# A change to a kernel

A Trainium2 kernel in raw Bass for eight cores. Each change is traced through the code before it is run; then its result is given, and at the end why.

## The inputs

From the reference program:

~~~python
D_MODEL = 1024
BATCH = 4
SEQ = 4096
DEPTH = 1
MEM_LEN = 256
POOL_WINDOWS = (2, 4, 8, 16)
POOL_GROUPS = 4
POOL_GROUP_DIM = D_MODEL // 8
POOL_WIDTH = POOL_GROUPS * POOL_GROUP_DIM
RET_HEADS = 4
RET_QK_DIM = D_MODEL // 8
RET_V_DIM = D_MODEL // 4
RET_QK_WIDTH = RET_HEADS * RET_QK_DIM
RET_V_WIDTH = RET_HEADS * RET_V_DIM
RET_CHUNK = 128
ROPE_BASE = 10000.0
XA_HEADS = 4
XA_HEAD_DIM = D_MODEL // 8
XA_WIDTH = XA_HEADS * XA_HEAD_DIM
N_BRANCHES = 3
IN_WIDTHS = (POOL_WIDTH, RET_QK_WIDTH, RET_QK_WIDTH, RET_V_WIDTH, RET_V_WIDTH, XA_WIDTH, N_BRANCHES * D_MODEL)
N_GROUPS = 4
EXPERTS_PER_GROUP = 8
TOP_K = 2
D_EXPERT = D_MODEL // 4
LN_EPS = 1e-5
ALPHA = (2.0 * DEPTH) ** 0.25
BETA = (8.0 * DEPTH) ** -0.25
kernel_name = 'hybrid_pool_retention_memory_hmoe'
~~~

The reference program's inputs, by name, type and shape, before any split over the cores:

~~~text
x: float32 [4, 4096, 1024]
mem: float32 [4, 256, 1024]
positions: int32 [4, 4096]
w_in: float32 [1, 1024, 7168]
w_pool_grp: float32 [1, 4, 128, 128]
pool_scale: float32 [1, 512]
ret_gn_w: float32 [1, 4, 256]
w_mem_kv: float32 [1, 1024, 1024]
w_br_pool: float32 [1, 512, 1024]
w_br_ret: float32 [1, 1024, 1024]
w_br_xa: float32 [1, 512, 1024]
w_out: float32 [1, 1024, 1024]
ln1_w: float32 [1, 1024]
ln1_b: float32 [1, 1024]
w_grp_router: float32 [1, 1024, 4]
b_grp_router: float32 [1, 4]
w_exp_router: float32 [1, 1024, 32]
b_exp_router: float32 [1, 32]
w_exp_gate: float32 [1, 4, 8, 1024, 256]
w_exp_up: float32 [1, 4, 8, 1024, 256]
w_exp_down: float32 [1, 4, 8, 256, 1024]
ln2_w: float32 [1, 1024]
ln2_b: float32 [1, 1024]
~~~

## The kernel

This version passes the check below. Parts that the changes do not touch are left out, as marked.

~~~python
from contextlib import ExitStack
import numpy as np
import concourse.bass as bass
import concourse.mybir as mybir
from concourse.bass_utils import run_bass_kernel_spmd
F32 = mybir.dt.float32
BF16 = mybir.dt.bfloat16
I32 = mybir.dt.int32
ALU = mybir.AluOpType
AF = mybir.ActivationFunctionType
AX = mybir.AxisListType
D = 1024
SEQ = 4096
T = 2048
NT = 16
# ... lines 16 to 21 left out
ALPHA = 2.0 ** 0.25
# ... lines 23 to 32 left out
def build_program():
# ... lines 34 to 36 left out
    x_own = din("x_own", [T, D])
# ... lines 38 to 65 left out
    with ExitStack() as es:
        def sb(name, shape, dt):
            return es.enter_context(nc.sbuf_tensor(name, list(shape), dt))
        def sem(name):
            return es.enter_context(nc.semaphore("s_" + name))
        A = sb("A", [128, 8, T], BF16)
        M = sb("M", [128, 8, T], BF16)
        ACC = sb("ACC", [128, NT, D], F32)
        RING = sb("RING", [128, NSLOT * 4096], BF16)
        ring = [RING[:, i * 4096:(i + 1) * 4096] for i in range(NSLOT)]
        UN = sb("UN", [128, 3072], F32)
        lnw = sb("lnw", [128, D], F32)
        lnb = sb("lnb", [128, D], F32)
# ... lines 79 to 116 left out
        S = h4(lnw[:])
        S_bf = [h4(lnb[:, i * 512:(i + 1) * 512].bitcast(BF16)) for i in range(2)]
        gnw = [x1Tlo[:].rearrange("p k c -> p (k c)").bitcast(F32), gates[:].rearrange("p t e -> p (t e)")[:, 0:512]]
        accb = ACC[:].rearrange("p t d -> p (t d)")
# ... lines 121 to 132 left out
        PB = [es.enter_context(nc.psum_tensor(f"pb{i}", [128, 1024], F32)) for i in range(4)]
        def bank(i):
            return PB[i // 2][:, (i % 2) * 512:(i % 2) * 512 + 512]
# ... lines 136 to 142 left out
        place_ap.append(UN[:, 0:2048].bitcast(BF16))
        tab_own = UN[:].rearrange("p (t c) -> p t c", t=NT)
# ... lines 145 to 148 left out
        wgrp_f = lnw[:, 0:512].rearrange("p (g d) -> p g d", g=4)
        wr32 = lnw[:, 512:800].rearrange("p (k n) -> p k n", k=8)
        wr_hif = lnb[:, 0:288].rearrange("p (k n) -> p k n", k=8)
# ... lines 152 to 162 left out
        exp_place = [RING[:, 6144:12288], RING[:, 18432:24576], Mb[:, 8192:14336], RING[:, 12288:18432], UN[:].bitcast(BF16), RING[:, 0:6144]]
# ... lines 164 to 213 left out
        s_ub, s_tail, s_ps, s_step, s_grp, s_yp, s_pool = sem("ub"), sem("tail"), sem("pooled"), sem("pstep"), sem("grp"), sem("yp"), sem("pool")
        s_mem, s_KmT, s_Vm, s_xqT, s_se, s_mx, s_ex = sem("mem"), sem("KmT"), sem("Vm"), sem("xqT"), sem("scores"), sem("max"), sem("exp_")
        s_rs, s_pn, s_pt, s_pT, s_pv, s_yx = sem("rs"), sem("pn"), sem("pt"), sem("pT"), sem("pv"), sem("yx")
        s_lnw, s_xo, s_x1d = sem("lnwb"), [sem(f"xo_yl{i}") for i in range(4)], [sem(f"x1d_out{i}") for i in range(4)]
        s_res, s_nmean, s_sq, s_s1, s_r1, s_nmr = sem("res"), sem("nmean"), sem("sq"), sem("s1"), sem("r1"), sem("nmr")
        s_nrm, s_lw, s_x1, s_hib, s_lob = sem("nrm"), sem("lw"), sem("x1"), sem("hib"), sem("lob")
# ... lines 220 to 225 left out
        s_yl = s_xo[0:3]
# ... lines 227 to 237 left out
        def act_table(e, which):
            e.wait_ge(s_tabd, 5 * which + 5)
            e.activation(out=tabs[1 - which][:, :, 0:128], in_=tmpA, func=AF.Sin, scale=float(-2.0 * np.pi)).then_inc(s_tab, 1)
            e.wait_ge(s_tab, 2 * which + 1)
            e.copy(out=tabs[1 - which][:, :, 128:192], in_=tabs[1 - which][:, :, 0:64]).then_inc(s_tab, 1)
        def dve_table(e, which, part):
# ... lines 244 to 248 left out
            if part == 1:
                e.tensor_scalar(out=tmpA[:, :, 64:128], in0=tmpA[:, :, 0:64], scalar1=0.25, scalar2=None, op0=ALU.add).then_inc(s_tabd, 1)
            elif part == 2:
                e.tensor_copy(out=tmpI, in_=tmpA).then_inc(s_tabd, 1)
            elif part == 3:
# ... lines 254 to 256 left out
        def dve_consts(e):
            e.memset(onesb[:], 1.0)
            e.memset(epsT[:, 0:1], LN_EPS)
            e.memset(epsA, LN_EPS / ALPHA ** 2)
# ... lines 261 to 335 left out
        def act_kd(e, t):
            e.wait_ge(s_kr, t + 1)
            for h in range(4):
                ins = e.activation(out=kd[:, t, h * 128:(h + 1) * 128], in_=pt12[t % 2][:, h, :], func=AF.Identity,
                                   scale=kdp[:, 4 * t + h:4 * t + h + 1])
# ... lines 341 to 363 left out
        def dve_prev_rot(e, t):
# ... lines 365 to 379 left out
            e.tensor_tensor(out=t12[:, :, 64:128], in0=pt34[:, :, 0:64], in1=pt34[:, :, 64:128], op=ALU.add).then_inc(s_kr, 1)
# ... lines 381 to 412 left out
        kqps, yps, vps = PB[0], h4(PB[1][:]), h4(PB[2][:])
# ... lines 414 to 420 left out
        def pe_two(e, t, pr, names, ready):
            for hf in range(2):
# ... lines 423 to 425 left out
                for k in range(8):
                    ins = e.matmul(PB[pr][:, hf * 512:(hf + 1) * 512], lhsT=xT[:, k, t * 128:(t + 1) * 128], rhs=wv[:, k, :],
# ... lines 428 to 485 left out
        def act_vd(e, t):
# ... lines 487 to 489 left out
            for h in range(4):
                ins = e.activation(out=vd[t % 2][:, h, :], in_=vps[:, h, :], func=AF.Identity, scale=kdec[:, h:h + 1])
            ins.then_inc(s_vd, 1)
        def act_yn(e, t):
# ... lines 494 to 496 left out
            for h in range(4):
                ins = e.activation(out=h4(yn)[:, h, :], in_=yps[:, h, :], func=AF.Identity, scale=rstd[:, h:h + 1], bias=nm[:, h:h + 1])
# ... lines 499 to 502 left out
        def act_own(e):
            act_S0(e)
            act_vd(e, 0)
            for t in range(NT):
# ... lines 507 to 519 left out
                e.activation(out=sg, in_=PB[0][:], func=AF.Silu).then_inc(s_sg, 1)
            act_Z(e, NT - 2)
            act_yn(e, NT - 1)
        def dve_rot(e, t):
            src = h8(PB[0][:])
# ... lines 525 to 540 left out
            e.tensor_tensor(out=qk[:, :, 64:128], in0=t34[:, :, 0:64], in1=t34[:, :, 64:128], op=ALU.add).then_inc(s_qkr, 1)
        def dve_norm(e, t):
# ... lines 543 to 553 left out
            e.tensor_tensor(out=ve, in0=mv[:, :, 1], in1=eps2, op=ALU.add).then_inc(s_nm, 1)
# ... lines 555 to 570 left out
        def dve_own(e):
# ... lines 572 to 574 left out
            for t in range(NT):
                if t > 0:
                    dve_norm(e, t - 1)
                if t + 1 < NT:
# ... lines 579 to 581 left out
                    for h in range(4):
                        ins = e.scalar_tensor_tensor(out=S[:, h, :], in0=S[:, h, :], scalar=GAMC[h], in1=vps[:, h, :], op0=ALU.mult, op1=ALU.add)
# ... lines 584 to 613 left out
        memT = UN[:, 0:1024].bitcast(BF16).rearrange("p (k m) -> p k m", k=8)
        KmT = UN[:, 1024:1536].bitcast(BF16).rearrange("p (h m) -> p h m", h=4)
        Vm = UN[:, 1536:2048].bitcast(BF16).rearrange("p (c n) -> p c n", c=2)
        sig1 = [UN[:, 2048 + i * 512:2560 + i * 512] for i in range(2)]
# ... lines 618 to 660 left out
        xqT = [h4(t_[:].bitcast(BF16)) for t_ in (lnw, lnb)]
        P = [h4(acc_f32(XA0, 1024)), h4(UN[:, 0:1024])]
        Pn = [acc_bf16(XA0 + 4096, 1024), UN[:, 2048:2560].bitcast(BF16)]
        pT = [acc_bf16(XA0 + 6144, 1024).rearrange("p (q s) -> p q s", q=8), UN[:, 2560:3072].bitcast(BF16).rearrange("p (q s) -> p q s", q=8)]
# ... lines 665 to 671 left out
        scps = h4(PB[1][:])
# ... lines 673 to 750 left out
        def pe_grp(e, i):
            e.wait_ge(s_ps, i + 1)
            if i > 0:
                e.wait_ge(s_yp, i)
# ... lines 755 to 782 left out
        def act_xq(e, n):
# ... lines 784 to 787 left out
            e.activation(out=xqT[g % 2][:, h, :], in_=bank(n % 2), func=AF.Copy, scale=XSC).then_inc(s_xqT, 1)
        def act_exp(e, i):
# ... lines 790 to 792 left out
            for h in range(4):
                ins = e.activation(out=P[i % 2][:, h, :], in_=scps[:, h, :], func=AF.Exp, bias=nmx[i % 2][:, h:h + 1], accum_out=sums[i % 2][:, h:h + 1])
# ... lines 795 to 800 left out
        def act_pool(e, i):
            gi, g = i // NG, i % NG
            e.wait_ge(s_u, i + 2)
            if i > 0:
                e.wait_ge(s_ps, i)
# ... lines 806 to 810 left out
        def act_tail(e, i):
            if i % NG < NG - 1:
                e.wait_ge(s_step, i + 1)
                e.wait_ge(s_ps, i + 1)
                e.copy(out=ub[0][:, 0:16], in_=ub[0][:, UW - 16:UW]).then_inc(s_tail, 1)
        def act_yp(e, i):
            gi, g = i // NG, i % NG
            e.wait_ge(s_grp, i + 1)
            e.activation(out=YP[:, gi, g * 512:(g + 1) * 512], in_=bank(7), func=AF.Identity, scale=pscale[:, gi:gi + 1]).then_inc(s_yp, 1)
# ... lines 820 to 865 left out
        def dve_pool(e, i):
            gi, g = i // NG, i % NG
            e.wait_ge(s_ub, i + 1)
            if i > 0:
                e.wait_ge(s_ps, i)
            cur = 0
            for s_ in range(gi + 1):
                sh = 1 << s_
                nxt = 1 if cur != 1 else 2
                ins = e.tensor_tensor(out=ub[nxt][:, sh:UW], in0=ub[cur][:, sh:UW], in1=ub[cur][:, 0:UW - sh], op=ALU.add)
# ... lines 876 to 878 left out
                cur = nxt
            ins.then_inc(s_step, 1)
            e.wait_ge(s_step, i + 1)
            if i > 0:
                e.wait_ge(s_grp, i)
            ins = e.scalar_tensor_tensor(out=pooled, in0=ub[cur][:, 16:UW], scalar=float(1.0 / WINS[gi]), in1=ub[0][:, 16:UW],
                                         op0=ALU.mult, op1=ALU.subtract)
            if g == 0:
                ins.then_inc(s_pool, 1)
                e.wait_ge(s_pool, own())
                e.tensor_tensor(out=ub[cur][:, 16:32], in0=ub[cur][:, 16:32], in1=invcnt[:, gi, :], op=ALU.mult).then_inc(s_pool, 1)
                e.wait_ge(s_pool, own())
                ins = e.tensor_tensor(out=pooled[:, 0:16], in0=ub[cur][:, 16:32], in1=ub[0][:, 16:32], op=ALU.subtract)
            ins.then_inc(s_ps, 1)
        def dve_xa(e):
            e.wait_ge(s_yn, NT)
            for i in range(18):
                if i < 16:
                    dve_max(e, i)
                if 1 <= i <= 16:
                    dve_pool(e, i - 1)
                if i < 16:
                    dve_rs(e, i)
                if i >= 2:
                    dve_pT(e, i - 2)
        sig = [acc_f32(XA0 + i * 2048, 512) for i in range(4)]
        tm = [acc_bf16(XA0 + 8192 + i * 1024, 512) for i in range(4)]
        def pe_gate02(e, n):
            it, br = n // 2, n % 2
            j, g = it // 4, it % 4
            gn = (("gt0a", "gt0b"), ("gt2a", "gt2b"))[br][it // 16]
            if it % 16 == 0:
                e.wait_ge(*landed(gn))
            if n >= 4:
                e.wait_ge(s_sig, n - 3)
            for k in range(8):
                ins = e.matmul(bank(n % 4), lhsT=w8(gn)[:, k, (j % 4) * 128:(j % 4) * 128 + 128], rhs=xT[:, k, g * 512:(g + 1) * 512],
                               start=(k == 0), stop=(k == 7))
            ins.then_inc(s_gt02, 1)
        def pe_merge02(e):
            e.wait_ge(s_yx, 16)
            e.wait_ge(s_yp, 16)
            e.wait_ge(*landed("wbp"))
            e.wait_ge(*landed("wbx"))
            for n in range(64):
                it, br = n // 2, n % 2
                j, g = it // 4, it % 4
                if n >= 4:
                    pe_gate02(e, n)
                    e.wait_ge(s_mm, n - 3)
                for k in range(4):
                    ins = e.matmul(bank(4 + n % 4), lhsT=w4(("wbp", "wbx")[br])[:, k, j * 128:(j + 1) * 128],
                                   rhs=(YP, YX)[br][:, k, g * 512:(g + 1) * 512], start=(k == 0), stop=(k == 3))
                ins.then_inc(s_br02, 1)
        def act_merge02(e):
            e.wait_ge(s_pn, 16)
            e.wait_ge(s_pt, 16)
            for n in range(64):
                e.wait_ge(s_gt02, n + 1)
                if n >= 4:
                    e.wait_ge(s_mm, n - 3)
                e.activation(out=sig[n % 4], in_=bank(n % 4), func=AF.Sigmoid).then_inc(s_sig, 1)
        def dve_merge02(e):
            e.wait_ge(s_yp, 16)
            e.wait_ge(s_ps, 16)
            for it in range(32):
                j, g = it // 4, it % 4
                cols = slice(g * 512, (g + 1) * 512)
                for br in range(2):
                    n = 2 * it + br
                    e.wait_ge(s_br02, n + 1)
                    e.wait_ge(s_sig, n + 1)
                    if it >= 2:
                        e.wait_ge((s_Ma, s_M)[br], it - 1)
                    e.tensor_tensor(out=tm[n % 4], in0=bank(4 + n % 4), in1=sig[n % 4], op=ALU.mult).then_inc(s_mm, 1)
                for br in range(2):
                    n = 2 * it + br
                    e.wait_ge(s_mm, n + 1)
                    if br == 1:
                        e.wait_ge(s_Ma, it + 1)
# ... lines 959 to 969 stand in the diff
        def logits(t):
            return bank(6 + t % 2)[:, 0:36]
# ... lines 972 to 994 stand in the diff
        def pe_out(e):
            e.wait_ge(*landed("wo0"))
            e.wait_ge(*landed("wo1"))
            e.wait_ge(s_mm, 64)
            e.wait_ge(s_M, 32)
            for s in range(NT + 4):
                if s < NT:
                    if s >= 2:
                        e.wait_ge(s_res, s - 1)
                    for hf in range(2):
                        for k in range(8):
                            ins = e.matmul(PB[s % 2][:, hf * 512:(hf + 1) * 512], lhsT=M[:, k, s * 128:(s + 1) * 128], rhs=wv_out[hf][:, k, :],
                                           start=(k == 0), stop=(k == 7))
                    ins.then_inc(s_ao, 1)
                t = s - 3
                if 0 <= t < NT:
                    e.wait_ge(s_hib, t + 1)
                    if t > 0:
                        e.wait_ge(s_x1T, t)
                    for k in range(8):
                        ins = e.transpose(out=tph[:, k, :], in_=hib[t % 4][:, k * 128:(k + 1) * 128], identity=identb[:])
                    ins.then_inc(s_tph, 1)
                    e.wait_ge(s_lob, t + 1)
                    if t > 0:
                        e.wait_ge(s_xlo, t)
                    for k in range(8):
                        ins = e.transpose(out=tpl[:, k, :], in_=lob[t % 2][:, k * 128:(k + 1) * 128], identity=identb[:])
                    ins.then_inc(s_tpl, 1)
                t = s - 4
                if t >= 0:
                    e.wait_ge(s_x1T, t + 1)
                    e.wait_ge(s_xlo, t + 1)
                    if t >= 2:
                        e.wait_ge(s_gate, t - 1)
                    for k in range(8):
                        e.matmul(logits(t), lhsT=x1T[t % 2][:, k, :], rhs=wr_hi[:, k, :], start=(k == 0), stop=False)
                        e.matmul(logits(t), lhsT=x1Tl[t % 2][:, k, :], rhs=wr_hi[:, k, :], start=False, stop=False)
                        ins = e.matmul(logits(t), lhsT=x1T[t % 2][:, k, :], rhs=wr_lo[:, k, :], start=False, stop=(k == 7))
                    ins.then_inc(s_rt, 1)
        def act_out(e):
            for s in range(NT + 3):
# ... lines 1036 to 1042 stand in the diff
                if t >= 0:
                    e.wait_ge(s_tph, t + 1)
                    if t >= 2:
                        e.wait_ge(s_rt, t - 1)
# ... lines 1047 to 1053 stand in the diff
                    if t >= 4:
                        e.wait_ge(s_tph, t - 3)
                        e.wait_ge(s_lob, t - 3)
                        e.wait_ge(s_x1d[t % 4], 16 * (t // 4))
                    e.copy(out=hib[t % 4], in_=ACC[:, t, :]).then_inc(s_hib, 1)
        def dve_out(e):
            for s in range(NT + 5):
                if s < NT:
# ... lines 1062 to 1068 stand in the diff
                t = s - 1
                if 0 <= t < NT:
# ... lines 1071 to 1077 stand in the diff
                    if t >= 2:
                        e.wait_ge(s_rt, t - 1)
                    e.tensor_copy(out=x1Tl[t % 2], in_=tpl).then_inc(s_xlo, 1)
                t = s - 5
                if t >= 0:
                    e.wait_ge(s_rt, t + 1)
                    e.tensor_tensor(out=gates[:, t, :], in0=logits(t), in1=br32[:], op=ALU.add).then_inc(s_gate, 1)
                if s < NT:
                    e.wait_ge(s_s1, s + 1)
                    e.reciprocal(out=r1, in_=s1).then_inc(s_r1, 1)
                    e.wait_ge(s_r1, s + 1)
                    e.tensor_scalar(out=nmr, in0=nmean, scalar1=r1, scalar2=None, op0=ALU.mult).then_inc(s_nmr, 1)
# ... lines 1090 to 1096 stand in the diff
                if t >= 2:
                    e.wait_ge(s_tpl, t - 1)
                e.tensor_tensor(out=lob[t % 2], in0=ACC[:, t, :], in1=hib[t % 4], op=ALU.subtract).then_inc(s_lob, 1)
        un = lambda o, n: UN[:, o:o + n]
        g3 = lambda o, n: un(o, NT * n).rearrange("p (t e) -> p t e", t=NT)
        bc3 = lambda a, n: a.unsqueeze(2).broadcast_to([128, NT, n])
        row3 = lambda a, n: a.unsqueeze(1).broadcast_to([128, NT, n])
        gmax, gsum, pgrp, gidx, m1, m2, i1, i2, e2 = [un(i * 16, 16) for i in range(9)]
        Lgs, oh, ge, tg = [g3(144 + i * 64, 4) for i in range(4)]
        sel, sel2, eq1, eq2, mk1, mk2 = [g3(400 + i * 128, 8) for i in range(6)]
        cntf, nbf, pfa, pfb, exf, Dv = [un(1168 + i * 32, 32) for i in range(6)]
        cnti = un(1360, 32).bitcast(I32)
        ecmp = un(1392, NDYN * 32).rearrange("p (j e) -> p j e", j=NDYN)
        edyn = un(2384, NDYN)
        pos, posi_, coli, ri, colf, rf = [un(2416 + i * 32, 32) for i in range(6)]
        posi_, coli, ri = [a_.bitcast(I32) for a_ in (posi_, coli, ri)]
        lst, ldd, ldst = [un(2608 + i * 64, NCOL) for i in range(3)]
        w1 = wk[:, 0:16]
        w2 = wk[:, 16:32]
        MK = m_bf16(0, 1024).rearrange("p (k t e) -> p k t e", k=2, t=NT)
        MM = m_bf16(2048, 512).rearrange("p (t e) -> p t e", t=NT)
        ga = m_f32(4096, 512).rearrange("p (t e) -> p t e", t=NT)
        gb = m_f32(6144, 512).rearrange("p (t e) -> p t e", t=NT)
        POS = m_f32(8192, 512).rearrange("p (t e) -> p t e", t=NT)
        PSEL = m_f32(10240, 1024).rearrange("p (k t e) -> p k t e", k=2, t=NT)
        E4M = m_f32(14336, 512)
        OR = m_bf16(16384, 32 * 128).rearrange("p (j r) -> p j r", j=32)
        OC = Ab[:, 8192:8192 + 32 * 2 * NCOL].rearrange("p (j c) -> p j c", j=32)
        NXG = 8
        XG = [Ab[:, i * 1024:(i + 1) * 1024] for i in range(NXG)]
        XGT = [Ab[:, 8192 + i * 1024:8192 + (i + 1) * 1024].rearrange("p (k s) -> p k s", k=8) for i in range(2)]
        sa = [Ab[:, 10240 + i * 512:10240 + (i + 1) * 512].bitcast(F32) for i in range(2)]
        hb = [Ab[:, 11264 + i * 256:11264 + (i + 1) * 256] for i in range(2)]
        hT = [Ab[:, 11776 + i * 256:11776 + (i + 1) * 256].rearrange("p (c s) -> p c s", c=2) for i in range(2)]
        yb = [m_f32(i * 4096, 1024) for i in range(4)] + [Ab[:, 12288 + i * 2048:12288 + (i + 1) * 2048].bitcast(F32) for i in range(2)]
        E4 = gates[:, :, 4:36].rearrange("p t (g e) -> p t g e", g=4)
        E4Mg = E4M.rearrange("p (t g e) -> p t g e", t=NT, g=4)
        E4Me = E4M.rearrange("p (t g e) -> p t e g", t=NT, g=4)
        io4 = row3(i4m, 4)
        io8 = row3(i8m, 8)
        rkps = bank(0)
        rk3 = rkps.rearrange("p (t e) -> p t e", t=NT)
        cps = bank(1)[:, 0:32]
        lps = bank(2)[:, 0:2 * NCOL]
        n_sort, n_cols = [0], []
        def step():
            n_sort[0] += 1
            return n_sort[0]
        def dve_sort(e):
            e.wait_ge(s_gate, NT)
            e.tensor_reduce(out=gmax, in_=Lg, axis=AX.X, op=ALU.max).then_inc(s_sort, 1)
            e.wait_ge(s_sort, step())
            e.tensor_tensor(out=Lgs, in0=Lg, in1=bc3(gmax, 4), op=ALU.subtract).then_inc(s_sort, 1)
            e.wait_ge(s_sort, step())
            e.scalar_tensor_tensor(out=tg, in0=Lgs, scalar=0.0, in1=io4, op0=ALU.is_equal, op1=ALU.mult).then_inc(s_sort, 1)
            e.wait_ge(s_sort, step())
            e.tensor_reduce(out=gidx, in_=tg, axis=AX.X, op=ALU.min).then_inc(s_sort, 1)
            e.wait_ge(s_sort, step())
            e.tensor_tensor(out=oh, in0=io4, in1=bc3(gidx, 4), op=ALU.is_equal).then_inc(s_sort, 1)
            e.wait_ge(s_sort, step())
            e.tensor_tensor(out=E4Mg, in0=E4, in1=oh.unsqueeze(3).broadcast_to([128, NT, 4, 8]), op=ALU.mult).then_inc(s_sort, 1)
            e.wait_ge(s_sort, step())
            e.tensor_reduce(out=sel, in_=E4Me, axis=AX.X, op=ALU.add).then_inc(s_sort, 1)
            e.wait_ge(s_sort, step())
            for src, m, eq, ii, mk in ((sel, m1, eq1, i1, mk1), (sel2, m2, eq2, i2, mk2)):
                if src is sel2:
                    e.scalar_tensor_tensor(out=sel2, in0=mk1, scalar=-1.0e30, in1=sel, op0=ALU.mult, op1=ALU.add).then_inc(s_sort, 1)
                    e.wait_ge(s_sort, step())
                e.tensor_reduce(out=m, in_=src, axis=AX.X, op=ALU.max).then_inc(s_sort, 1)
                e.wait_ge(s_sort, step())
                e.tensor_tensor(out=eq, in0=src, in1=bc3(m, 8), op=ALU.is_equal).then_inc(s_sort, 1)
                e.wait_ge(s_sort, step())
                e.tensor_tensor(out=eq, in0=eq, in1=io8, op=ALU.mult).then_inc(s_sort, 1)
                e.wait_ge(s_sort, step())
                e.tensor_reduce(out=ii, in_=eq, axis=AX.X, op=ALU.min).then_inc(s_sort, 1)
                e.wait_ge(s_sort, step())
                e.tensor_tensor(out=mk, in0=io8, in1=bc3(ii, 8), op=ALU.is_equal).then_inc(s_sort, 1)
                e.wait_ge(s_sort, step())
            ohb = oh.unsqueeze(3).broadcast_to([128, NT, 4, 8])
            for k, mk in ((0, mk1), (1, mk2)):
# ... lines 1177 to 1180 left out
            e.tensor_tensor(out=MM, in0=MK[:, 0], in1=MK[:, 1], op=ALU.add).then_inc(s_mk, 1)
            e.wait_ge(s_cnt, 1)
            e.tensor_scalar(out=cntf, in0=cps, scalar1=-128.0, scalar2=0.0, op0=ALU.add, op1=ALU.max).then_inc(s_sort, 1)
            e.wait_ge(s_sort, step())
            e.tensor_scalar(out=cnti, in0=cntf, scalar1=127.0, scalar2=None, op0=ALU.add).then_inc(s_sort, 1)
# ... lines 1186 to 1191 left out
            for i, sh in enumerate((1, 2, 4, 8, 16)):
                nxt = (pfa, pfb)[i % 2]
                e.tensor_copy(out=nxt[:, 0:sh], in_=cur[:, 0:sh])
                e.tensor_tensor(out=nxt[:, sh:32], in0=cur[:, sh:32], in1=cur[:, 0:32 - sh], op=ALU.add).then_inc(s_sort, 1)
# ... lines 1196 to 1200 left out
            e.scalar_tensor_tensor(out=Dv, in0=exf, scalar=128.0, in1=dbase, op0=ALU.mult, op1=ALU.add).then_inc(s_sort, 1)
# ... lines 1202 to 1204 left out
            e.tensor_tensor(out=gb, in0=rk3, in1=row3(e128, 32), op=ALU.add).then_inc(s_sort, 1)
            e.wait_ge(s_sort, step())
            e.tensor_tensor(out=POS, in0=ga, in1=gb, op=ALU.add).then_inc(s_sort, 1)
# ... lines 1208 to 1212 left out
            e.tensor_reduce(out=pos.rearrange("p (k t) -> p k t", k=2), in_=PSEL, axis=AX.X, op=ALU.add).then_inc(s_sort, 1)
# ... lines 1214 to 1235 left out
            e.scalar_tensor_tensor(out=ldst, in0=lps[:, NCOL:2 * NCOL], scalar=128.0, in1=ldd, op0=ALU.mult, op1=ALU.add).then_inc(s_sort, 1)
            e.wait_ge(s_sort, step())
            e.scalar_tensor_tensor(out=iyt[:], in0=lst, scalar=-1.0, in1=ldst, op0=ALU.add, op1=ALU.add).then_inc(s_sort, 1)
# ... lines 1239 to 1243 left out
            e.tensor_reduce(out=edyn, in_=ecmp, axis=AX.X, op=ALU.add).then_inc(s_sort, 1)
            e.wait_ge(s_sort, step())
            e.scalar_tensor_tensor(out=idw[:], in0=edyn, scalar=128.0, in1=pcol0.broadcast_to([128, NDYN]), op0=ALU.mult, op1=ALU.add).then_inc(s_idx, 1)
            e.wait_ge(s_exp, 1)
            e.tensor_reduce(out=gsum, in_=ge, axis=AX.X, op=ALU.add).then_inc(s_sort, 1)
# ... lines 1249 to 1252 left out
            e.tensor_scalar(out=w2, in0=e2, scalar1=1.0, scalar2=None, op0=ALU.add).then_inc(s_sort, 1)
# ... lines 1254 to 1256 left out
            e.scalar_tensor_tensor(out=w1, in0=w1, scalar=1.0 / ALPHA, in1=pgrp, op0=ALU.mult, op1=ALU.mult).then_inc(s_sort, 1)
# ... lines 1258 to 1342 left out
        def pe_down(e, u):
# ... lines 1344 to 1348 left out
            for hf in range(2):
                for fc in range(2):
                    ins = e.matmul(PB[1 + u % 2][:, hf * 512:(hf + 1) * 512], lhsT=hT[u % 2][:, fc, :],
# ... lines 1352 to 1364 left out
        def act_moe(e):
            for u in range(NU + 2):
# ... lines 1367 to 1378 left out
                if v >= 0:
# ... lines 1380 to 1382 left out
                    e.copy(out=yb[v % NYB][:, 0:512], in_=PB[1 + v % 2][:, 0:512]).then_inc(s_yA, 1)
# ... lines 1384 to 1390 left out
        def dve_moe(e):
            dve_xgt(e, 0)
            dve_xgt(e, 1)
            for u in range(NU + 2):
# ... lines 1395 to 1401 left out
                if v >= 0:
# ... lines 1403 to 1405 left out
                    e.tensor_copy(out=yb[v % NYB][:, 512:1024], in_=PB[1 + v % 2][:, 512:1024]).then_inc(s_yD, 1)
# ... lines 1407 to 1435 left out
        def act_final(e):
            for t in range(NT):
                sm, nmean, ss, sd, r_ = f_sm(t)
                e.wait_ge(s_fd, t + 1)
                e.activation(out=sqf, in_=ACC[:, t, :], func=AF.Square, bias=nmean, accum_out=ss).then_inc(s_fact, 1)
                e.wait_ge(s_fact, 2 * t + 1)
                e.activation(out=sd, in_=ss, func=AF.Sqrt, scale=1.0 / D, bias=epsA).then_inc(s_fact, 1)
        def dve_final(e):
            e.wait_ge(s_idx, 3)
            e.wait_ge(s_lnw, 64)
            for i in range(NT + 1):
                if i < NT:
                    a = ACC[:, i, :]
                    sm, nmean, ss, sd, r_ = f_sm(i)
                    e.wait_ge(s_yl[i % 3], 32 * (i // 3 + 1) + 64)
                    e.scalar_tensor_tensor(out=a, in0=YL[(i % 3) * 2], scalar=w1[:, i:i + 1], in1=a, op0=ALU.mult, op1=ALU.add).then_inc(s_fa, 1)
                    e.wait_ge(s_fa, 2 * i + 1)
                    e.scalar_tensor_tensor(out=a, in0=YL[(i % 3) * 2 + 1], scalar=w2[:, i:i + 1], in1=a, op0=ALU.mult, op1=ALU.add,
                                           accum_out=sm).then_inc(s_fa, 1)
                    e.wait_ge(s_fa, 2 * i + 2)
                    e.tensor_scalar(out=nmean, in0=sm, scalar1=-1.0 / D, scalar2=None, op0=ALU.mult).then_inc(s_fd, 1)
                if i > 0:
                    t = i - 1
                    o = ob[t % 4]
                    sm, nmean, ss, sd, r_ = f_sm(t)
# ... lines 1461 to 1463 left out
                    e.scalar_tensor_tensor(out=o, in0=ACC[:, t, :], scalar=nmean, in1=lnw[:], op0=ALU.add, op1=ALU.mult).then_inc(s_fw, 1)
# ... lines 1465 to 1467 left out
                    e.scalar_tensor_tensor(out=o, in0=o, scalar=r_, in1=lnb[:], op0=ALU.mult, op1=ALU.add).then_inc(s_fb, 1)
# ... lines 1469 to 1571 left out
        def sp_prog(e):
# ... lines 1573 to 1577 left out
            e.wait_ge(s_x1, NT)
            e.dma_start(out=lnw[:], in_=ln2_w.partition_broadcast(128)).then_inc(s_lnw, 16)
            e.dma_start(out=lnb[:], in_=ln2_b.partition_broadcast(128)).then_inc(s_lnw, 16)
# ... lines 1581 to 1664 left out
def kernel(x, mem, positions, w_in, w_pool_grp, pool_scale, ret_gn_w, w_mem_kv, w_br_pool, w_br_ret,
# ... lines 1666 to 1695 left out
    for c in range(8):
# ... lines 1697 to 1700 left out
        m["x_own"] = np.ascontiguousarray(x[b, hf * T:(hf + 1) * T])
# ... lines 1702 to 1714 left out
~~~

## The check

Each version is built for the chip and then run in the instruction-level simulator with its race detector on. The run must end, and the outputs must be finite and agree with the reference within bounds. A version can fail by a data race, a semaphore race, a deadlock, NaN or inf, wrong values, a read of memory that it has not written, or a refusal by the build. The simulator fills memory that was never written with NaN and refuses most reads of bytes that still belong to an earlier tile. The race detector takes semaphore waits and drains, with what follows from them, as order. Queue order serves between TensorE's matmuls and transposes, except in the row-tile case below; on another engine it does not order a compute instruction's write after an earlier compute instruction's read, whatever the distance. It also counts as data races, when nothing orders them, two engines on one PSUM bank and 32-partition quadrant, reads included; two matmuls from different row tiles of one tiling mode into one bank and quadrant; and two Pool instructions in which different Q7 cores both read or both write the same 16 partitions, the cores being counted from each operand's start partition. A wait on an engine's compute instruction covers its earlier compute instructions. Most reads of SBUF or PSUM bytes last written under another tensor's name are refused, padding included.

## Change 1, to the kernel above

~~~diff
--- before.py
+++ after.py
@@ -959,11 +959,11 @@
                     e.tensor_tensor(out=M[:, j, cols], in0=M[:, j, cols], in1=tm[n % 4], op=ALU.add).then_inc((s_Ma, s_M)[br], 1)
         wv_out = [w8("wo0"), w8("wo1")]
         xo = [Ab[:, i * 2048:(i + 1) * 2048].bitcast(F32) for i in range(4)]
+        xo_first = [ACC[:, NT - 1, :], UN[:, 2048:3072]]
         hib = [Ab[:, 8192 + i * 1024:8192 + (i + 1) * 1024] for i in range(4)]
         lob = [Ab[:, 12288 + i * 1024:12288 + (i + 1) * 1024] for i in range(2)]
         x1T = [Ab[:, 14336 + i * 1024:15360 + i * 1024].rearrange("p (k c) -> p k c", k=8) for i in range(2)]
         x1Tl = [x1Tlo[:], UN[:, 2560:3072].bitcast(BF16).rearrange("p (k c) -> p k c", k=8)]
-        sqo = UN[:, 2048:2560].bitcast(BF16)
         tph = bank_bf(4).rearrange("p (k c) -> p k c", k=8)
         tpl = bank_bf(5).rearrange("p (k c) -> p k c", k=8)
         Lg = gates[:, :, 0:4]
@@ -972,23 +972,31 @@
         def ln_small(t):
             o = 80 + t % 2 * 20
             return [small[:, o + i:o + i + 1] for i in range(6)]
+        def xo_of(t):
+            return xo_first[t] if t < 2 else xo[t % 4]
         def sp_xo(e, t):
-            if t >= 4:
+            if t >= 6:
                 e.wait_ge(s_x1, t - 3)
-            e.dma_start(out=xo[t % 4], in_=x_own[t * 128:(t + 1) * 128, :]).then_inc(s_xo[t % 4], 16)
+            elif t >= 4:
+                e.wait_ge(s_xo[t % 4], 16)
+            e.dma_start(out=xo_of(t), in_=x_own[t * 128:(t + 1) * 128, :]).then_inc(s_xo[t % 4], 16)
         def sp_out(e):
             e.wait_ge(s_yx, 16)
             e.wait_ge(s_se, 16)
             e.dma_start(out=lnw[:], in_=ln1_w.partition_broadcast(128)).then_inc(s_lnw, 16)
             e.dma_start(out=lnb[:], in_=ln1_b.partition_broadcast(128)).then_inc(s_lnw, 16)
+            e.wait_ge(s_yp, 16)
+            e.wait_ge(s_ps, 16)
+            for t in range(2):
+                sp_xo(e, t)
             e.wait_ge(s_gt02, 64)
-            for t in range(4):
+            for t in range(2, 6):
                 sp_xo(e, t)
             e.wait_ge(s_br02, 64)
             for u in (0, 1, 3):
                 sp_expert(e, u)
             for t in range(NT):
-                if t + 4 < NT:
+                if 6 <= t + 4 < NT:
                     sp_xo(e, t + 4)
                 e.wait_ge(s_hib, t + 1)
                 e.dma_start(out=x1d[t * 128:(t + 1) * 128, :], in_=hib[t % 4]).then_inc(s_x1d[t % 4], 16)
@@ -1036,7 +1044,7 @@
                 if s < NT:
                     sm, nmean, ss, s1, r1, nmr = ln_small(s)
                     e.wait_ge(s_nmean, s + 1)
-                    e.activation(out=sqo, in_=xo[s % 4], func=AF.Square, bias=nmean, accum_out=ss).then_inc(s_sq, 1)
+                    e.activation(out=ACC[:, s, :], in_=xo_of(s), func=AF.Square, bias=nmean, accum_out=ss).then_inc(s_sq, 1)
                     e.wait_ge(s_sq, s + 1)
                     e.activation(out=s1, in_=ss, func=AF.Sqrt, scale=1.0 / D, bias=epsT[:, 0:1]).then_inc(s_s1, 1)
                 t = s - 3
@@ -1047,7 +1055,7 @@
                     e.copy(out=x1T[t % 2], in_=tph).then_inc(s_x1T, 1)
                 if s < NT:
                     e.wait_ge(s_nmr, s + 1)
-                    e.activation(out=xo[s % 4], in_=xo[s % 4], func=AF.Identity, scale=r1, bias=nmr).then_inc(s_nrm, 1)
+                    e.activation(out=xo_of(s), in_=xo_of(s), func=AF.Identity, scale=r1, bias=nmr).then_inc(s_nrm, 1)
                 t = s - 1
                 if 0 <= t < NT:
                     e.wait_ge(s_x1, t + 1)
@@ -1062,7 +1070,7 @@
                     sm, nmean, ss, s1, r1, nmr = ln_small(s)
                     e.wait_ge(s_ao, s + 1)
                     e.wait_ge(s_xo[s % 4], 16 * (s // 4 + 1))
-                    e.scalar_tensor_tensor(out=xo[s % 4], in0=xo[s % 4], scalar=ALPHA, in1=PB[s % 2][:], op0=ALU.mult, op1=ALU.add,
+                    e.scalar_tensor_tensor(out=xo_of(s), in0=xo_of(s), scalar=ALPHA, in1=PB[s % 2][:], op0=ALU.mult, op1=ALU.add,
                                            accum_out=sm).then_inc(s_res, 1)
                     e.wait_ge(s_res, s + 1)
                     e.tensor_scalar(out=nmean, in0=sm, scalar1=-1.0 / D, scalar2=None, op0=ALU.mult).then_inc(s_nmean, 1)
@@ -1071,7 +1079,7 @@
                     e.wait_ge(s_nrm, t + 1)
                     if t == 0:
                         e.wait_ge(s_lnw, 32)
-                    e.tensor_tensor(out=xo[t % 4], in0=xo[t % 4], in1=lnw[:], op=ALU.mult).then_inc(s_lw, 1)
+                    e.tensor_tensor(out=xo_of(t), in0=xo_of(t), in1=lnw[:], op=ALU.mult).then_inc(s_lw, 1)
                 t = s - 3
                 if 0 <= t < NT:
                     e.wait_ge(s_tpl, t + 1)
@@ -1090,7 +1098,7 @@
                 t = s - 1
                 if 0 <= t < NT:
                     e.wait_ge(s_lw, t + 1)
-                    e.tensor_tensor(out=ACC[:, t, :], in0=xo[t % 4], in1=lnb[:], op=ALU.add).then_inc(s_x1, 1)
+                    e.tensor_tensor(out=ACC[:, t, :], in0=xo_of(t), in1=lnb[:], op=ALU.add).then_inc(s_x1, 1)
         def pool_out(e):
             for t in range(NT):
                 e.wait_ge(s_hib, t + 1)
~~~

### Trace

1. The diff, hunk by hunk.
 - `xo_first = [ACC[:, NT - 1, :], UN[:, 2048:3072]]`: new homes for xo tiles 0 and 1, 1024 fp32 each. `sqo` is removed.
 - `xo_of(t)`: t<2 gives xo_first, else `xo[t % 4]`.
 - `sp_xo`: t>=6 waits `s_x1 >= t-3`; t=4,5 wait `s_xo[t%4] >= 16`.
 - `sp_out`: after the lnw/lnb loads, waits `s_yp 16` and `s_ps 16`, loads tiles 0,1; after `s_gt02 64` loads 2..5; the loop loads from 6.
 - `act_out`: Square's elementwise output moves from `sqo` to `ACC[:, s, :]`; the normalisation uses xo_of.
 - `dve_out`: residual, lnw multiply and final add use xo_of.

2. Shapes. `ACC` is [128, 16, 1024] fp32, so `ACC[:, 15, :]` is [128,1024]; `UN[:, 2048:3072]` is also 1024 fp32. The Square writes fp32 SBUF, legal for ScalarE. No new allocation appears. Operands of the fused ops start at partition 0.

3. UN overlap. `x1Tl[1] = UN[:, 2560:3072]` as bf16 overlaps the upper half of xo_first[1]. It is written by DVE `e.tensor_copy(out=x1Tl[t % 2], in_=tpl)` at t=1, in dve_out trip s=4. Last use of xo_first[1]: `ACC[:, 1, :] = xo_of(1)+lnb` on DVE in trip s=2, incrementing s_x1 to 2. Is that read ordered with the later DVE write, since queue order does not count? The copy at t=1 waits `s_tpl >= 2`. PE's second tpl transpose waits `s_lob >= 2`; lob of tile 1 reads `ACC[:,1,:]` and `hib[1]`, and the hib copy waits `s_x1 >= 2`. The chain s_x1=2, s_hib=2, s_lob=2, s_tpl=2, copy covers the read. Closed.

4. Other UN[2048:3072] users before the load. `sig1` (2048..3072), `Pn[1]` (2048..2560), `pT[1]` (2560..3072); tab_own covers all of UN, and so does an expert place `UN[:].bitcast(BF16)`. SP waits `s_yx 16`, `s_se 16` first. Pn[1] is read by the PE transposes making s_pt, and pT[1] by the PV matmuls feeding s_yx. s_yx>=16 implies every PV matmul and, by its dependence on s_pT and s_pt, the reads of Pn. The sig1 merge precedes attention; P[1] sits at UN 0:1024, outside. Does the old `sqo` write on ACT rely on the same? It came after s_nmean, and act_merge02 waits s_pn and s_pt. The new load is earlier, but s_yx already covers pT and Pn reads. Is the expert place UN, index 4, used by sp_expert(0,1,3)? Not 4, so no. Closed.

5. ACC[:, 15, :] before the load. ACC is scratch for the xa phase through acc_f32/acc_bf16 at XA0, plus `sig`, `tm`. XA0 is in a left-out line, as are the accb users. Tile 15 is flat fp32 columns 15360..16384 of 16384. `sig` and `tm` take XA0 to XA0+12288 in some unit: acc_f32(XA0 + i*2048, 512) has bytes or bf16 spacing 2048; 512 fp32 is 2048 bytes, so bytes. ACC has 65536 bytes per partition; tile 15 is bytes 61440..65536. The new waits `s_yp 16` and `s_ps 16` point at pooling buffers, `ub` and `pooled`, living near the end of ACC: the author waits precisely for their last users. Are those covered? s_ps=16: last pooled write on DVE, with ub reads before it by DVE. s_yp=16 implies s_grp=16, so PE has read pooled. act_tail for i=15 is skipped since 15 % 4 = 3. act_pool reads PSUM and writes ub, covered by s_ub → s_ps. Closed as far as these buffers go.

6. Does merge scratch reach tile 15? The loads now run while merge02 is going: `sig`, `tm` need XA0+12288 <= 61440. XA0 regions: P[0] at XA0 (4096 bytes), Pn[0] at +4096, pT[0] at +6144 to +8192; pooling buffers after or elsewhere. YP and YX also are read through merge02 and their places are left out; they are 4*2048 bf16 = 16 KiB each. Whether any lies in tile 15 cannot be read here.

7. Square into `ACC[:, s, :]`. Trips s=0..15. At s=0, ACC[:,0,:] is written by ACT after `s_nmean >= 1`. What was in ACC tile 0? The merge data read by PE (YX). So the merge reads, and DVE's via s_M and s_Ma, are complete. Earlier ACT writes to `sig` are covered by s_sig → s_mm. Closed.

8. Square against the DVE add. The add writes ACC[:, t] in trip s=t+1 after s_lw>=t+1, s_nrm>=t+1; ACT's normalisation at tile t waits s_nmr>=t+1, which follows s_s1 and so s_sq. Write-after-write is ordered: s_sq → s_s1 → s_r1 → s_nmr → s_nrm → s_lw → add. Hib and lob read ACC[:,t] only after s_x1. Values overwritten in full. Closed.

9. ACC[:, 15] as xo_first[0] against Square at s=15. The last reader of xo_first[0] is the DVE add of tile 0, s_x1=1; Square 15 waits s_nmean=16, a DVE instruction after it, and ACT itself waited s_x1>=1 for hib 0. Does any Square in between touch tile 15? Only s=15. Closed.

10. Semaphore s_xo. Tile 0 increments s_xo[0], tile 4 the same semaphore. DVE waits 16 for t=0, 32 for t=4. Tile 4's load waits `s_xo[0] >= 16` before issue, so the increments do not mix. xo[0] and xo[1] are new at that point, since tiles 0,1 lived elsewhere; the buffer is Ab[0:4096], free after `s_gt02 64` (xT readers) as before. Tile 8 at s_xo[0]: loop t=4 issues it after s_x1>=5, which implies DVE waited 32. Tile 6 in loop t=2: waits s_x1>=3, so xo[2] from tile 2 is done and s_xo[2]=16. Tile 7 waits 4; tile 15 waits 12. Could DVE's wait of 16 for tile 0 race with tile 4's increment? The issue is ordered after 16 is reached, and an increment past a monotone wait leaves that wait satisfied, but a detector that wants increment ordered with wait might object. The earlier pattern had tile 4 issued after s_x1>=1, hence after DVE's own wait of 16; now DVE's wait for 16 may come after tile 4 raised the count to 32. All increments meeting 16 are tile 0's 16, since tile 4 starts only after them. So no different increments can meet the wait. s_yl reuses s_xo[0:3] with 64 from four loads each of 0,4,8,12: total 64 still. Closed.

11. Deadlock. SP's new waits s_yp, s_ps come before `s_gt02 64`. Neither depends on later SP work unless a weight load sits after; pe_merge02 itself waits s_yp 16 before its gates beyond the start, so s_gt02 64 already implied it. Only the order of waits moves. SP's in-order loop: trips t=0,1 skip the load; tile 6 at t=2 waits s_x1 3, produced from tiles 2..5 without SP stores beyond hib 1. s_x1=3 needs no later SP action. Closed.

12. Tile 1 in `UN` meets gate/sort scratch only after s_gate; `Lg` uses gates. x1Tl[1] router reads come later. lnw and lnb: s_yx and s_se waits unchanged.

13. Weighing. No printed fault stands. The riskiest access is the DMA into `ACC[:, NT - 1, :]` during merge02; `e.wait_ge(s_yp, 16)` and `e.wait_ge(s_ps, 16)` close the pooling part, while YP, YX and XA0 places are unseen. Next is x1Tl[1] over xo_first[1], closed by the s_tpl chain. The forecast is a pass, with residual risk in tile 15's earlier owners and the s_xo overlap.

Verdict before the run: it passes the check (chance of passing: 77 in 100).

### Result

The version passed the check. It also gave the right result on a Trainium2 chip.

## Why change 1 passed

A near version failed with a semaphore race:

~~~text
SemaphoreRace: DVE (I-10933) waits for semaphore $204 s_xo_yl0 >= 16, which can be met by SP (I-13115) (incremented it to 16) and also by SP (I-13120) (incremented it to 32): on hardware the wait may pass after either.
~~~

From that version to this one:

~~~diff
--- before.py
+++ after.py
@@ -978,4 +978,6 @@
             if t >= 6:
                 e.wait_ge(s_x1, t - 3)
+            elif t >= 4:
+                e.wait_ge(s_xo[t % 4], 16)
             e.dma_start(out=xo_of(t), in_=x_own[t * 128:(t + 1) * 128, :]).then_inc(s_xo[t % 4], 16)
         def sp_out(e):
~~~

The change loads residual tiles 0 and 1 early into `xo_first`, so tiles 4 and 5 become the first users of `xo[0]` and `xo[1]` and go out right after `s_gt02`, no longer behind an `s_x1` wait. Yet tile 4 still increments the semaphore of tile 0, `s_xo[0]`. DVE's wait for tile 0 is `e.wait_ge(s_xo[s % 4], 16 * (s // 4 + 1))`, that is 16.

Without the `elif`, nothing made the second load start after the first had landed. The near version's message shows this: the wait `s_xo_yl0 >= 16` could be met by one SP load (to 16) or another (to 32). Only tiles 0, 4, 8 and 12 among the residual loads use `s_xo[0]`, so these are tiles 0 and 4. `e.wait_ge(s_xo[t % 4], 16)` makes SP issue tile 4 only once all 16 are in, so the first 16 can come from tile 0 alone; tile 5 likewise on `s_xo[1]`.

The rule comes from the message, and the Trainium skill's DMA page gives the hardware reason: two DMAs in flight on one semaphore can fill its count before the first has fully landed. The early load into `ACC[:, NT - 1, :]` and `UN[:, 2048:3072]` was the other risk; the pass reports no race there.

The trace in hindsight. Step 10 decided it: tile 4 starts only after tile 0's 16, so one increment meets the wait. Its doubt that the detector "might object" is settled by the pass.

Step 10 also says "xT readers"; for `s_gt02` that fits `pe_gate02`.

Step 11's "produced from tiles 2..5" is false: `s_x1` reaches 3 with the adds of tiles 0, 1 and 2. Their loads, and that of tile 3, whose residual DVE handles first, are issued before SP's wait, so the conclusion stands. Step 12 is loose but harmless. Step 4's "The sig1 merge precedes attention" rests on left-out lines, as do steps 5 and 6 on `XA0`, `YP`, `YX` and `ub`; the simulator found no race at tile 15, which settles those doubts for the detector, and the chip run gave the right result.

Step 10's "64 from four loads each of 0,4,8,12" recounts correctly: four loads of 16.

To carry over. When a prefetch is moved to a fresh buffer and its old buffer wait is dropped, check whether two DMAs on one semaphore can now be in flight together, and, where a wait takes the first one's count alone, that the later one is issued only after the earlier count is complete.
